# A change to a kernel

A Trainium2 kernel in Tile. Each change is traced through the code before it is run; then its result is given, and at the end why.

## The inputs

From the reference program:

~~~python
D_MODEL = 4096
BATCH = 1
SEQ = 256
DEPTH = 1
D_MIX = D_MODEL
RWKV_W = D_MIX // 2
CONV_W = D_MIX - RWKV_W
HEAD_SIZE = 64
N_HEADS = RWKV_W // HEAD_SIZE
LORA_W = 96
LORA_A = 96
CONV_K = 31
NORM_EPS = 1e-6
LN_EPS = 1e-5
GN_EPS = 1e-5 * HEAD_SIZE
SHIFT_COLS = 3 * RWKV_W + LORA_W + LORA_A
IN_COLS = SHIFT_COLS + RWKV_W + 2 * CONV_W + CONV_W
kernel_name = "hybrid_rwkv7_conformer_parallel"
_first_inputs = setup_inputs
_narrow_inputs = setup_inputs
~~~

The reference program's inputs, by name, type and shape:

~~~text
x: float32 [1, 256, 4096]
norm_pre_g: float32 [4096]
w_in: float32 [4096, 14528]
mu_shift: float32 [6336]
w0: float32 [2048]
w_lora_up: float32 [96, 2048]
a0: float32 [2048]
a_lora_up: float32 [96, 2048]
k_k: float32 [2048]
k_a: float32 [2048]
r_k: float32 [32, 64]
lnx_g: float32 [2048]
lnx_b: float32 [2048]
conv_w: float32 [31, 2048]
conv_b: float32 [2048]
cln_g: float32 [2048]
cln_b: float32 [2048]
w_pw2: float32 [2048, 2048]
b_pw2: float32 [2048]
w_out: float32 [4096, 4096]
norm_post_g: float32 [4096]
~~~

## The kernel

This version passes the check below. Parts that the changes do not touch are left out, as marked.

~~~python
from contextlib import ExitStack
import numpy as np
import concourse.bass as bass
import concourse.tile as tile
from concourse import mybir
from concourse._compat import with_exitstack
F32 = mybir.dt.float32
F32R = mybir.dt.float32r
AF = mybir.ActivationFunctionType
ALU = mybir.AluOpType
AX = mybir.AxisListType
PSUM = bass.MemoryType.PSUM
DRAM = bass.MemoryType.DRAM
P = 128
T = 256
D = 4096
W = 2048
NK = D // P
LORA = 96
CK = 31
CH = 32
NCH = T // CH
BN = 512
KC = 2
COL = dict(r=0, k=2048, v=4096, low=6144, g=6336, gv=8384, gg=10432, gc=12480)
PT = 2
RL0 = (BN + 2 * LORA) // 2
WARM = 8
SLACK = 0.0
CREDIT = 1500.0
HI_LEAD, LO_LEAD = 4, 3
APART = 4
X_EVERY = 8
MANUAL = {mybir.EngineType.PE, mybir.EngineType.DVE, mybir.EngineType.Activation}
DECAY = float(np.exp(-0.5))
PV = {}
_o = 0
for _n, _w in (("mu", 48), ("w0", 16), ("a0", 16), ("k_k", 16), ("k_a", 16),
               ("r_k", 16), ("lnx_g", 16), ("lnx_b", 16), ("conv_b", 16), ("cln_g", 16),
               ("cln_b", 16), ("conv_w", 16 * CK)):
    PV[_n] = (_o, _o + _w)
    _o += _w
PV_N = _o
CS = {}
_o = 0
for _n, _w in (("ident", 128), ("mask", 128), ("mean", 128), ("rst", NCH * (CH + 1)),
               ("bones", 128), ("eye", 16 * CH)):
    CS[_n] = (_o, _o + _w)
    _o += _w
CS_N = _o
def constants():
    c = np.zeros((P, CS_N), np.float32)
    p = np.arange(P)
    a, b = CS["ident"]
    c[:, a:b] = np.eye(P)
    a, b = CS["mask"]
    s = (p % CH)[:, None]
    j = np.arange(CH)[None, :]
    c[:, a:b] = np.concatenate([j >= s, j > s, j > s, j >= s], axis=1)
    a, b = CS["bones"]
    c[:, a:b] = (p[:, None] // 64) == (p[None, :] // 64)
    a, b = CS["mean"]
    c[:, a:b] = 1.0 / W
    a, b = CS["rst"]
    c[:, a:b] = (np.arange(NCH * (CH + 1)) % (CH + 1) != 0)[None, :]
    a, b = CS["eye"]
    l = np.arange(16)[None, :, None] % 8
    k = np.arange(CH)[None, None, :]
    c[:, a:b] = (k == 4 * l + (p // 32)[:, None, None]).reshape(P, 16 * CH)
    return c
class Meter:
    def __init__(self, eng, cost):
        self.eng = eng
        self.cost = cost
        self.ns = 0.0
    def __getattr__(self, name):
        f = getattr(self.eng, name)
        def g(*args, **kw):
            self.ns += self.cost(name, args, kw)
            return f(*args, **kw)
        return g
def _free(ap):
    n = 1
    for d in ap.shape[1:]:
        n *= d
    return n
def dve_cost(name, args, kw):
    n = _free(kw["in_"] if "in_" in kw else (kw["out"] if "out" in kw else args[0]))
    if name == "reciprocal":
        return 6.3 * n + 70
    if name in ("memset", "tensor_copy"):
        return 0.53 * n + 70
    if name == "scalar_tensor_tensor":
        return 1.04 * n + 130
    return 1.04 * n + 70
_table = [None]
def act_cost(name, args, kw):
    t = kw["func"]
    ns = 0.0
    if t not in (AF.Copy, AF.Identity, AF.Square) and t != _table[0]:
        _table[0] = t
        ns = 1290.0
    ap = sum(not isinstance(kw.get(k, 1.0), float) for k in ("scale", "bias"))
    return 0.84 * _free(kw["out"]) + 90 + 93 * ap + ns
def pe_cost(name, args, kw):
    n = _free(args[0])
    if name == "transpose":
        return 55.0
    if args[1].dtype == F32R:
        return 0.417 * n + 3.0
    return max(1.69 * n, 80.0) if args[1].shape[0] == P else 45.0
class Side:
    def __init__(self, meters, turn):
        self.turn = turn
        self.lanes = {}
        self.meters = meters
        self.base = [-1e9] * len(meters)
    def add(self, lane, gen):
        self.lanes.setdefault(lane, []).append(gen)
    def one(self, lane):
        q = self.lanes.get(lane)
        while q:
            r = next(q[0], "end")
            if r == "end":
                q.pop(0)
                continue
            return r
        return "wait"
    def step(self):
        self.turn()
        pe = self.meters[-1].ns
        for i, m in enumerate(self.meters[:-1]):
            self.base[i] = max(self.base[i], pe - m.ns - CREDIT)
        room = lambda: all(m.ns + b < pe + SLACK for m, b in zip(self.meters[:-1], self.base))
        lanes = sorted(self.lanes)
        while lanes and room():
            lanes = [l for l in lanes if room() and self.one(l) == 0]
    def drain(self, cond):
        while cond():
            self.turn()
            if all([self.one(l) == "wait" for l in sorted(self.lanes)]):
                assert not cond()
    def busy(self):
        return any(self.lanes.values())
@with_exitstack
def hybrid(ctx: ExitStack, tc, a, out):
# ... lines 147 to 149 left out
    vec = Meter(nc.vector, dve_cost)
    pe = Meter(nc.tensor, pe_cost)
    one = ctx.enter_context(tc.tile_pool(name="one", bufs=1))
    wp = ctx.enter_context(tc.tile_pool(name="wp", bufs=3))
    xp = ctx.enter_context(tc.tile_pool(name="xp", bufs=1))
    cvp = ctx.enter_context(tc.tile_pool(name="cvp", bufs=1))
    ptp = ctx.enter_context(tc.tile_pool(name="ptp", bufs=2))
    dr = ctx.enter_context(tc.tile_pool(name="dr", bufs=1, space=DRAM))
    ps_acc = ctx.enter_context(tc.tile_pool(name="ps_acc", bufs=4, space=PSUM))
    ps_tp = ctx.enter_context(tc.tile_pool(name="ps_tp", bufs=2, space=PSUM))
    ps_ch = ctx.enter_context(tc.tile_pool(name="ps_ch", bufs=1, space=PSUM))
    c_dr = dr.tile([4, P, 2, 512], F32, name="c_dr")
    y_dr = dr.tile([8, P, 512], F32, name="y_dr")
    sgc_dr = dr.tile([4, P, 1024], F32, name="sgc_dr")
    rec_dr = dr.tile([2, NCH, P, 4, 4, P], F32, name="rec_dr")
    bv_dr = dr.tile([8, P, 512], F32, name="bv_dr")
    n_dr = dr.tile([8, 4, 8, CH, CH], F32, name="n_dr")
    x_dr = dr.tile([8, 4, 8, CH, CH], F32, name="x_dr")
    cst = one.tile([P, CS["bones"][0]], F32, name="cst")
    pv = one.tile([P, PV_N], F32, name="pv")
    mlow = one.tile([LORA, 2], F32, name="mlow")
    def cs(n):
        return cst[:, CS[n][0]:CS[n][1]]
    def par(n, i):
        return pv[:, PV[n][0] + i:PV[n][0] + i + 1]
    omu = one.tile([P, 48], F32, name="omu")
    oka = one.tile([P, 16], F32, name="oka")
    omlow = one.tile([LORA, 2], F32, name="omlow")
    eps = one.tile([P, 3], F32, name="eps")
    rstd = one.tile([P, 2], F32, name="rstd")
    ss2 = one.tile([P, 2, D // BN], F32, name="ss2")
    lowh = one.tile([LORA, 2, T], F32R, name="lowh")
    lowl = one.tile([LORA, 2, T], F32R, name="lowl")
    bones = one.tile([P, P], F32R, name="bones")
    csum = one.tile([P, T], F32, name="csum")
    ident = cs("ident")
    def load_params():
        nc.sync.dma_start(out=cst, in_=a["cst"][:, 0:CS["bones"][0]])
        rw["bones"] = rw["pool"].tile([P, P], F32, name="c_sq", bufs=1)
        nc.sync.dma_start(out=rw["bones"], in_=a["cst"][:, CS["bones"][0]:CS["bones"][1]])
        nc.sync.dma_start(out=pv, in_=a["pv"])
        nc.sync.dma_start(out=mlow, in_=a["mlow"])
    def derive_params():
        hi_of(bones, rw["bones"])
        mu0, mu1 = PV["mu"]
        vec.tensor_scalar(out=omu, in0=pv[:, mu0:mu1], scalar1=-1.0, scalar2=1.0, op0=ALU.mult, op1=ALU.add)
        k0, k1 = PV["k_a"]
        vec.tensor_scalar(out=oka, in0=pv[:, k0:k1], scalar1=-1.0, scalar2=1.0, op0=ALU.mult, op1=ALU.add)
        vec.tensor_scalar(out=omlow, in0=mlow, scalar1=-1.0, scalar2=1.0, op0=ALU.mult, op1=ALU.add)
    def turn():
        tpn[0] -= tpf[0]
        tpf[0] = 0
# ... lines 202 to 207 left out
    def tp_get(shape):
        tpn[0] += 1
        return ps_tp.tile(shape, F32, name="tp")
    def tp_put():
        tpf[0] += 1
    ptn = [0]
    def pt_get(shape):
        ptn[0] += 1
        return ptp.tile(shape, F32, name="pt")
    def pt_put():
        ptn[0] -= 1
    def pt_wait():
        while ptn[0] >= PT:
            yield "wait"
    def tp_wait():
        while tpn[0] >= 2:
            yield "wait"
    def hi_of(hi, src):
        act(out=hi, in_=src, func=AF.Copy)
    def lo_of(lo, src, hi):
        vec.tensor_tensor(out=lo, in0=src, in1=hi.bitcast(F32), op=ALU.subtract)
    xT_v = a["xT"].rearrange("(kt p) t -> p kt t", p=P)
    xk_v = a["x"].rearrange("(tt p) d -> p tt d", p=P)
    XTAG = ["c_ar", "c_q", "c_bkt", "c_uv"]
    def x_load(i):
        if i < 4:
            st["xc"] = rw["pool"].tile([P, 4, T + 1], F32, name=XTAG[i], bufs=1)
        elif i % 2 == 0:
            st["xc"] = rw["pool"].tile([P, 8, T + 1], F32, name="c_st", bufs=2)
        o = 4 * (i % 2) if i > 3 else 0
        t = st["xc"][:, o:o + 4, :]
        if i == 0:
            for k in range(KC):
                (nc.sync if k else nc.scalar).dma_start(out=t[:, k, :], in_=xT_v[:, k, :])
                load(0, k)
            for k in range(KC):
                load(1, k)
            nc.sync.dma_start(out=t[:, KC:4, :], in_=xT_v[:, KC:4, :])
        else:
            nc.sync.dma_start(out=t, in_=xT_v[:, 4 * i:4 * i + 4, :])
        st["xr", i] = t
    def x_hi(kt):
        act(out=st["lh"][:, kt, :], in_=st["xr", kt // 4][:, kt % 4, 0:T], func=AF.Identity, scale=st["xr", kt // 4][:, kt % 4, T:T + 1])
    def x_lo(kt):
        vec.scalar_tensor_tensor(out=st["ll"][:, kt, :], in0=st["xr", kt // 4][:, kt % 4, 0:T], scalar=st["xr", kt // 4][:, kt % 4, T:T + 1],
                                 in1=st["lh"][:, kt, :].bitcast(F32), op0=ALU.mult, op1=ALU.subtract)
    def x_rows(i):
        t = rw["pool"].tile([P, D // 4], F32, name=("c_y", "t_bk")[i % 2], bufs=1)
        nc.sync.dma_start(out=t, in_=xk_v[:, i // 4, (i % 4) * (D // 4):(i % 4 + 1) * (D // 4)])
        st["xs", i] = t
    def x_sq(i):
        t = st["xs", i]
        act(out=t, in_=t, func=AF.Square, accum_out=ss2[:, i // 4, i % 4:i % 4 + 1])
    def job_rstd():
        s1 = one.tile([P, 2], F32, name="s1")
        vec.tensor_reduce(out=s1, in_=ss2[:, :, 0:4], axis=AX.X, op=ALU.add)
        yield
        act(out=s1, in_=s1, func=AF.Sqrt, scale=1.0 / D, bias=eps[:, 0:1])
        yield
        vec.reciprocal(out=rstd, in_=s1)
        st["rstd"] = True
        yield
    def job_low(pl):
        lowT = rw["pool"].tile([LORA, 2, T], F32, name="t_0", bufs=1)
        yield from tp_wait()
        tp = tp_get([P, 2, T])
        for i in range(2):
            for tt in range(2):
                pe.transpose(tp[0:LORA, i, tt * P:(tt + 1) * P], pl[:, tt, i * LORA:(i + 1) * LORA], ident)
        yield
        for i in range(2):
            act(out=lowT[:, i, :], in_=tp[0:LORA, i, :], func=AF.Identity, scale=omlow[:, i:i + 1])
        yield
        for i in range(2):
# ... lines 282 to 291 left out
        yield
        rw["low"] = True
    MUO = dict(r=0, k=16, v=32)
    def transposes(tp, src, half):
        for q in range(2):
            for tt in range(2):
                c0 = (half * 2 + q) * P
                pe.transpose(tp[:, q, tt * P:(tt + 1) * P], src[:, tt, c0:c0 + P], ident)
    def job_shift(kind, g, pt):
        rp = rw["pool"]
        for half in range(2):
            u = 2 * g + half
            while u >= 2 and not rw.get(("prepd", u - 2)):
                yield "wait"
            dst = rp.tile([P, 2 * T], F32, name="s_" + kind, bufs=2)
# ... lines 307 to 312 left out
            for q in range(2):
                act(out=dv[:, q, :], in_=tp[:, q, :], func=AF.Identity, scale=omu[:, m + q:m + q + 1])
            yield
            for q in range(2):
                vec.scalar_tensor_tensor(out=dv[:, q, 1:], in0=tp[:, q, 0:T - 1], scalar=par("mu", m + q),
                                         in1=dv[:, q, 1:], op0=ALU.mult, op1=ALU.add)
            tp_put()
# ... lines 320 to 323 left out
    HS = [slice(0, 64), slice(64, 128)]
    BS = [slice(0, 32), slice(64, 96)]
    KS = [slice(32, 64), slice(96, 128)]
    VR = (BS, KS)
    UR = (KS, BS)
    DIAG = ((0, 0), (1, 1), (1, 0), (0, 1))
    C1 = CH + 1
    def e2(x):
        return x.rearrange("p (g e) t -> p g e t", e=2)
    def c3(x):
        return x[:, 0:512].rearrange("p (c t) -> p c t", t=CH)
    def hold(t):
        vec.memset(t, 0.0)
    def crossed(out, in_):
        nc.gpsimd.dma_start(out=out[HS[0]], in_=in_[HS[0]])
        for q in range(2):
            nc.gpsimd.dma_start(out=out[HS[1], q * T:(q + 1) * T], in_=in_[HS[1], (1 - q) * T:(2 - q) * T])
    def head_sums(src, tag):
        rp = rw["pool"]
        hi = rp.tile([P, 512], F32R, name="t_1", bufs=1)
        hi_of(hi, src)
        yield
        lo = rp.tile([P, 512], F32R, name=tag, bufs=1)
# ... lines 347 to 350 left out
        sums = tp_get([P, 512])
        pe.matmul(sums, bones, hi, start=True, stop=False)
        pe.matmul(sums, bones, lo, start=False, stop=True)
        yield
        return sums
    def job_prep(u):
        rp = rw["pool"]
        lw = rp.tile([LORA, 2, T], F32, name="t_bk", bufs=1)
        nc.gpsimd.dma_start(out=lw[:, 0, :], in_=a["w_lora_up"][:, u * T:(u + 1) * T])
        nc.gpsimd.dma_start(out=lw[:, 1, :], in_=a["a_lora_up"][:, u * T:(u + 1) * T])
        for _ in range(4):
            yield
        while "low" not in rw:
            yield "wait"
        lwh = rp.tile([LORA, 2, T], F32R, name="t_0", bufs=1)
        lwl = rp.tile([LORA, 2, T], F32R, name="t_1", bufs=1)
# ... lines 367 to 370 left out
        sw = rp.tile([P, 16, C1], F32, name="t_sw", bufs=1)
        vec.memset(sw[:, :, 0:1], 0.0)
        av = rp.tile([P, 512], F32, name="t_a", bufs=1)
        for i in range(2):
            yield from tp_wait()
            z = tp_get([P, 2, T])
            for q in range(2):
                qc = slice(q * P, (q + 1) * P)
                pe.matmul(z[:, q, :], lwh[:, i, qc], lowh[:, i, :], start=True, stop=False)
                pe.matmul(z[:, q, :], lwh[:, i, qc], lowl[:, i, :], start=False, stop=False)
                pe.matmul(z[:, q, :], lwl[:, i, qc], lowh[:, i, :], start=False, stop=True)
            yield
            for q in range(2):
                if i == 0:
                    act(out=sw[:, q * 8:(q + 1) * 8, 1:C1], in_=z[:, q, :].rearrange("p (c t) -> p c t", t=CH),
                        func=AF.Sigmoid, bias=par("w0", u * 2 + q))
                else:
                    act(out=av[:, q * T:(q + 1) * T], in_=z[:, q, :], func=AF.Sigmoid, bias=par("a0", u * 2 + q))
            tp_put()
        yield
        pi_ = rp.tile([P, 16, C1], F32, name="t_pi", bufs=1)
        for q in range(2):
            vec.tensor_tensor_scan(out=pi_[:, q * 8:(q + 1) * 8, :].rearrange("p c t -> p (c t)"),
                                   data0=cs("rst"),
                                   data1=sw[:, q * 8:(q + 1) * 8, :].rearrange("p c t -> p (c t)"),
                                   initial=0.0, op0=ALU.mult, op1=ALU.add)
            yield 0
        while not all((k, u) in rw for k in "krv"):
            yield "wait"
        ks, rs, vs = (rw[(k, u)] for k in "krv")
        ksv = ks.rearrange("p (q t) -> p q t", q=2)
        rsv = rs.rearrange("p (q t) -> p q t", q=2)
        t0 = rp.tile([P, 512], F32, name="t_0", bufs=1)
        t0v = t0.rearrange("p (q t) -> p q t", q=2)
        for q in range(2):
            act(out=t0v[:, q, :], in_=ksv[:, q, :], func=AF.Square, scale=par("k_k", u * 2 + q))
        yield
        pt_ = rp.tile([P, 16, C1], F32, name="t_sw", bufs=1)
        act(out=pt_, in_=pi_, func=AF.Exp, scale=-DECAY)
        yield
        act(out=pi_, in_=pi_, func=AF.Exp, scale=DECAY)
        sp = yield from head_sums(t0, "t_bk")
        t1 = rp.tile([P, 512], F32, name="t_1", bufs=1)
        act(out=t1, in_=sp, func=AF.Sqrt)
        tp_put()
        yield
        vec.tensor_scalar(out=t1, in0=t1, scalar1=1e-12, scalar2=None, op0=ALU.max)
        for q in range(4):
            vec.reciprocal(out=t1[:, q * P:(q + 1) * P], in_=t1[:, q * P:(q + 1) * P])
            yield 0
        kkn = rp.tile([P, 512], F32, name="t_0", bufs=1)
        for q in range(2):
            vec.scalar_tensor_tensor(out=kkn[:, q * T:(q + 1) * T], in0=ksv[:, q, :], scalar=par("k_k", u * 2 + q),
                                     in1=t1[:, q * T:(q + 1) * T], op0=ALU.mult, op1=ALU.mult)
            yield 0
        qd, un = u // 4, u % 4
        if un == 0:
            rw["quad", qd] = dict(pc=rp.tile([P, 4, 16], F32, name="c_pc", bufs=2))
        pc = rw["quad", qd]["pc"][:, un]
        ar = rp.tile([P, 16, 64], F32, name="c_ar", bufs=1)
        qs = rp.tile([P, 2, NCH, 64], F32, name="c_q", bufs=1)
        bkt = rp.tile([P, NCH, 2, 64], F32, name="c_bkt", bufs=1)
        uv = rp.tile([P, NCH, 2, 64], F32, name="c_uv", bufs=1)
        bk = rp.tile([P, NCH, 2, 64], F32, name="t_bk", bufs=1)
        ar4 = ar.rearrange("p (g e) (x t) -> p g (e x) t", e=2, x=2)
        bk8 = bk.rearrange("p (g e) q (x t) -> p g (e q x) t", e=2, x=2)
        vec.tensor_tensor(out=ar4[:, :, 1:3], in0=e2(c3(kkn)), in1=e2(pt_[:, :, 0:CH]), op=ALU.mult)
        yield 0
        kh = rp.tile([P, 512], F32, name="t_1", bufs=1)
        for q in range(2):
            act(out=kh[:, q * T:(q + 1) * T], in_=av[:, q * T:(q + 1) * T], func=AF.Identity,
                scale=par("k_a", u * 2 + q), bias=oka[:, u * 2 + q:u * 2 + q + 1])
        vec.tensor_tensor(out=ar4[:, :, 0::3], in0=e2(c3(rs)), in1=e2(pt_[:, :, 1:C1]), op=ALU.mult)
        yield 0
        for q in range(2):
            nc.gpsimd.dma_start(out=rec_dr[qd, :, :, un, 0, q * 64:q * 64 + 64].rearrange("c p x -> p c x"), in_=ar[:, q * 8:q * 8 + 8, :])
        vec.tensor_tensor(out=kkn, in0=kkn, in1=av, op=ALU.mult)
        yield 0
        for q in range(2):
            qc = slice(q * 8, q * 8 + 8)
            vec.tensor_tensor(out=bk8[:, :, 2 * q + 1:2 * q + 5:3], in0=e2(c3(kkn)[:, qc]), in1=e2(pi_[:, qc, 1:C1]), op=ALU.mult)
        yield
        vec.tensor_tensor(out=kh, in0=kh, in1=ks, op=ALU.mult)
        yield 0
        for q in range(2):
            qc = slice(q * 8, q * 8 + 8)
            vec.tensor_tensor(out=bk8[:, :, 2 * q:2 * q + 6:5], in0=e2(c3(kh)[:, qc]), in1=e2(pi_[:, qc, 1:C1]), op=ALU.mult)
        yield 0
        vec.tensor_copy(out=pc, in_=pt_[:, :, CH])
        yield
        bq = rp.tile([P, 512], F32, name="t_0", bufs=1)
        while tpn[0] > 0:
            yield "wait"
        qp = [tp_get([P, NCH, 64]) for _ in range(2)]
        for c in range(NCH):
            for q, h in DIAG:
                pe.matmul(qp[h][HS[q], c, :], bk[HS[h], c, q, :], ar[HS[h], q * 8 + c, :], start=True, stop=True)
        for q in range(2):
            vec.scalar_tensor_tensor(out=bq[:, q * T:(q + 1) * T], in0=rsv[:, q, :], scalar=par("r_k", u * 2 + q),
                                     in1=kh[:, q * T:(q + 1) * T], op0=ALU.mult, op1=ALU.mult)
        yield
        for h in range(2):
            vec.tensor_tensor(out=e2(qs[:, h]), in0=e2(qp[h]),
                              in1=cs("mask").rearrange("p (e j) -> p e j", e=2).unsqueeze(1).broadcast_to([P, 4, 2, 64]), op=ALU.mult)
            tp_put()
            yield 0
        for y in range(4):
            x = y % 2
            nc.gpsimd.dma_start(out=n_dr[u, y].rearrange("(h g) k j -> k h g j", h=2),
                                in_=qs[y * CH:(y + 1) * CH, :, 1 - x::2, x * CH:(x + 1) * CH])
        rw[("n", u)] = True
        for h in range(2):
            nc.gpsimd.dma_start(out=rec_dr[qd, :, :, un, 1, h * 64:h * 64 + 64].rearrange("c p x -> p c x"), in_=qs[:, h])
        bp = yield from head_sums(bq, "t_sw")
        bv = rp.tile([P, 512], F32, name="c_bv", bufs=1)
        vec.tensor_tensor(out=bv, in0=bp, in1=vs[:, 0:512], op=ALU.mult)
        crossed(bv_dr[u], bv)
        tp_put()
        yield
        for b in range(2):
            yield from tp_wait()
            t = tp_get([P, 4, P])
            for i in range(4):
                pe.transpose(t[:, i, :], bk[:, 4 * b + i].rearrange("p q x -> p (q x)"), ident)
            yield
            act(out=bkt[:, 4 * b:4 * b + 4], in_=t.rearrange("p c (h x) -> p c h x", h=2), func=AF.Copy)
            tp_put()
        for q in range(2):
            act(out=bk[:, 0:4, q, :].rearrange("p g (e t) -> p g e t", e=2), in_=e2(c3(vs)[:, q * 8:q * 8 + 8]), func=AF.Copy)
        yield
        yield from tp_wait()
        t = tp_get([P, 4, P])
        for i in range(4):
            pe.transpose(t[:, i, :], bk[:, i].rearrange("p q x -> p (q x)"), ident)
        yield
        for e in range(2):
            act(out=uv[:, e::2], in_=t.rearrange("p c (h x) -> p c h x", h=2), func=AF.Copy)
        tp_put()
        for i, t in ((2, bkt), (3, uv)):
            nc.gpsimd.dma_start(out=rec_dr[qd, :, :, un, i].rearrange("c p x -> p c x"), in_=t.rearrange("p c h x -> p c (h x)"))
        rw[("prepd", u)] = True
        yield
    def job_inv(pr):
        rp = rw["pool"]
        while ("n", 2 * pr + 1) not in rw or (pr > 1 and not rw.get(("done", pr // 2 - 1))):
            yield "wait"
        xi = rp.tile([P, 2, 8, CH], F32, name="t_x", bufs=1)
# ... lines 518 to 521 left out
        nt = rp.tile([P, 2, CH, CH], F32, name="c_y", bufs=1)
# ... lines 523 to 529 left out
        for k in range(CH - 1):
            l, m = k // 4 + 1, CH - 1 - k
            tm = rp.tile([P, 2, 8, CH], F32, name="c_sq", bufs=1)
            vec.tensor_tensor(out=tm[:, :, 0:l, 0:m], in0=xi[:, :, 0:l, k:k + 1].broadcast_to([P, 2, l, m]),
                              in1=nt[:, :, k:k + 1, k + 1:].broadcast_to([P, 2, l, m]), op=ALU.mult)
            yield 0
            vec.tensor_tensor(out=xi[:, :, 0:l, k + 1:], in0=xi[:, :, 0:l, k + 1:], in1=tm[:, :, 0:l, 0:m], op=ALU.subtract)
# ... lines 537 to 543 left out
        if pr % 2 == 0:
            quad["x"] = rp.tile([P, 4, 8, CH], F32, name="c_x", bufs=1)
        xt = quad["x"][:, pr % 2 * 2:pr % 2 * 2 + 2]
        for y in range(4):
            for un in range(2):
                for h in range(2):
                    nc.gpsimd.dma_start(out=xt[y * CH:(y + 1) * CH, un, h * 4:h * 4 + 4],
                                        in_=x_dr[2 * pr + un, y ^ (2 * h), h * 4:h * 4 + 4].rearrange("g i j -> i g j"))
        for _ in range(15):
# ... lines 553 to 555 left out
    def job_chain(qd):
        rp = rw["pool"]
        while ("prepd", 4 * qd + 3) not in rw or "xt" not in rw["quad", qd]:
            yield "wait"
        d = rw.pop(("quad", qd))
        pc, xt = d["pc"], d["xt"]
        ys = rp.tile([P, 4, 4, 2, 64], F32, name="c_y", bufs=1)
        S = pz = ry = None
        RX, RD = slice(0, 64), slice(64, 128)
        UN = range(4)
        recs = {}
        def fetch(c, half):
            if c < NCH:
                if half == 0:
                    recs[c] = rp.tile([P, 4, 4, 2, 64], F32, name="c_st", bufs=2)
                un = slice(2 * half, 2 * half + 2)
                hold(recs[c][:, 2 * half, 0, 0, 0:1])
                nc.gpsimd.dma_start(out=recs[c][:, un].rearrange("p n i h x -> p (n i h x)"), in_=rec_dr[qd, c, :, un].rearrange("p n i x -> p (n i x)"))
        def swap(x):
            return x.rearrange("p b n x -> p n b x")
        def outputs(c):
            for rows in (slice(0, P),) if c % 2 == 0 else KS:
                vec.tensor_tensor(out=ys[rows, c // 2], in0=swap(pz[rows, :, :, RX]), in1=ry[rows], op=ALU.add)
        for _ in range(8):
            yield
        for half in range(2):
            fetch(0, half)
            yield
            yield
        for _ in range(5):
            yield
        for c in range(NCH):
            vr, ur = VR[c % 2], UR[c % 2]
            ar, qs, bkt, uv = (recs[c][:, :, i] for i in range(4))
            if c > 0:
                outputs(c - 1)
                Sn = rp.tile([P, 4, 2, 64], F32, name="c_s", bufs=2)
                dec = pc[:, :, c - 1::8].unsqueeze(3).broadcast_to([P, 4, 2, 64])
                if S is None:
                    vec.tensor_tensor(out=Sn, in0=swap(pz[:, :, :, RD]), in1=dec, op=ALU.mult)
                else:
                    vec.tensor_tensor(out=Sn, in0=swap(pz[:, :, :, RD]), in1=S, op=ALU.add)
                    vec.tensor_tensor(out=Sn, in0=Sn, in1=dec, op=ALU.mult)
                S = Sn
                yield
                fetch(c + 1, 0)
                yield
                fetch(c + 1, 1)
            else:
                fetch(1, 0)
            pz = ps_ch.tile([P, 2, 4, P], F32, name="pz")
            for n in UN:
                for q, h in DIAG:
                    pe.matmul(pz[HS[q ^ h], h, n, RX], qs[vr[q], n, h, :], uv[vr[q], n, h, :], start=n == 0, stop=S is None and n == 3)
            for n in UN if S is not None else ():
                for q, h in DIAG:
                    pe.matmul(pz[HS[q ^ h], h, n, RX], ar[HS[h], n, q, :], S[HS[h], n, q, :], start=False, stop=n == 3)
            if c == 0:
                fetch(1, 1)
            yield
            ry = rp.tile([P, 4, 2, 64], F32, name="t_x", bufs=1)
            act(out=ry, in_=swap(pz[:, :, :, RX]), func=AF.Copy)
            yield
            for n in UN:
                for q, h in DIAG:
                    pe.matmul(pz[ur[q], h, n, RX], xt[ur[q ^ h], n, h * 4 + c // 2, :], ry[ur[q ^ h], n, h, :], start=True, stop=True)
            yield
            act(out=uv[ur[0]], in_=swap(pz[ur[0], :, :, RX]), func=AF.Copy, scale=-1.0)
            vec.tensor_scalar(out=uv[ur[1]], in0=swap(pz[ur[1], :, :, RX]), scalar1=-1.0, scalar2=None, op0=ALU.mult)
            yield
            for n in UN if c < NCH - 1 else ():
                for q, h in DIAG:
                    pe.matmul(pz[HS[h], q, n, RD], bkt[HS[q], n, h, :], uv[HS[q], n, h, :], start=True, stop=True)
            for n in UN:
                for q, h in DIAG:
                    ro, k0 = (KS, CH) if c % 2 else (HS, 0)
                    pe.matmul(pz[ro[q ^ h], h, n, RX], qs[ur[q], n, h, k0:], uv[ur[q], n, h, :], start=True, stop=True)
            yield
        outputs(NCH - 1)
        bvs = rp.tile([P, 4, 512], F32, name="c_st", bufs=2)
        for n in UN:
            nc.gpsimd.dma_start(out=bvs[:, n], in_=bv_dr[4 * qd + n])
        yield 0
        mv = rp.tile([P, 2, 32], F32, name="c_mv", bufs=1)
        mn, vr = mv[:, 0], mv[:, 1]
        y3 = ys.rearrange("p c n h x -> p (c n h) x")
        for b in range(4):
            sl = slice(b * 8, b * 8 + 8)
            vec.tensor_reduce(out=mn[:, sl], in_=y3[:, sl, :], axis=AX.X, op=ALU.add)
            yield 0
        vec.tensor_scalar(out=mn, in0=mn, scalar1=1.0 / 64, scalar2=None, op0=ALU.mult)
        for b in range(4):
            sl = slice(b * 8, b * 8 + 8)
            yb = y3[:, sl, :]
            vec.tensor_tensor(out=yb, in0=yb, in1=mn[:, sl].unsqueeze(2).broadcast_to([P, 8, 64]), op=ALU.subtract)
            yield
            yield
            sq = rp.tile([P, 8, 64], F32, name="c_sq", bufs=1)
            act(out=sq, in_=yb, func=AF.Square)
            yield
            vec.tensor_reduce(out=vr[:, sl], in_=sq, axis=AX.X, op=ALU.add)
            yield 0
        yield
        act(out=vr, in_=vr, func=AF.Sqrt, scale=1.0 / 64, bias=eps[:, 2:3])
        yield
        yield
        vec.reciprocal(out=vr, in_=vr)
        for b in range(4):
            sl = slice(b * 8, b * 8 + 8)
            yb = y3[:, sl, :]
            vec.tensor_tensor(out=yb, in0=yb, in1=vr[:, sl].unsqueeze(2).broadcast_to([P, 8, 64]), op=ALU.mult)
            yield 0
        yield
        for n in UN:
            u = 4 * qd + n
            yo = bvs[:, n].rearrange("p (c t) -> p c t", t=CH)
            yield from tp_wait()
            t = tp_get([P, 4, P])
            for i in range(4):
                pe.transpose(t[:, i, :], ys[:, i, n].rearrange("p h x -> p (h x)"), ident)
            yield
            for q in range(2):
                sl = slice(q * 8, q * 8 + 8)
                vec.scalar_tensor_tensor(out=yo[:, sl, :].rearrange("p (g e) t -> p g (e t)", e=2), in0=t[:, :, q * 64:q * 64 + 64],
                                         scalar=par("lnx_g", u * 2 + q), in1=yo[:, sl, :].rearrange("p (g e) t -> p g (e t)", e=2),
                                         op0=ALU.mult, op1=ALU.add)
            tp_put()
            crossed(y_dr[u], bvs[:, n])
        rw[("done", qd)] = True
        yield
    def job_conv(j, u):
        for half in range(2):
# ... lines 688 to 694 left out
            for q in range(2):
                up = cvp.tile([P, CK - 1 + T], F32, name="up", bufs=3)
                vec.memset(up[:, 0:CK - 1], 0.0)
                act(out=up[:, CK - 1:], in_=tp[:, q, :], func=AF.Copy)
                ups.append(up)
            tp_put()
            yield
            c0 = j * 4 + half * 2
            c = cvp.tile([P, 2, T], F32, name="cw", bufs=2)
            for q in range(2):
                ct = c0 + q
                vec.tensor_scalar(out=c[:, q, :], in0=ups[q][:, 0:T], scalar1=par("conv_w", ct * CK), scalar2=par("conv_b", ct),
                                  op0=ALU.mult, op1=ALU.add)
            yield 0
            for k in range(1, CK):
                for q in range(2):
                    ct = c0 + q
                    vec.scalar_tensor_tensor(out=c[:, q, :], in0=ups[q][:, k:k + T], scalar=par("conv_w", ct * CK + k),
                                             in1=c[:, q, :], op0=ALU.mult, op1=ALU.add)
                    yield 0
            if c0 == 0:
                vec.tensor_tensor(out=csum, in0=c[:, 0, :], in1=c[:, 1, :], op=ALU.add)
            else:
                for q in range(2):
                    vec.tensor_tensor(out=csum, in0=csum, in1=c[:, q, :], op=ALU.add)
            nc.gpsimd.dma_start(out=c_dr[j, :, half], in_=c.rearrange("p q t -> p (q t)"))
    def job_ln():
        yield from open_conv()
        cp = cv["pool"]
        c = cp.tile([P, 16, T], F32, name="c_c")
# ... lines 725 to 729 left out
        m = tp_get([P, T])
        pe.matmul(m, cs("mean"), csum, start=True, stop=True)
        yield
        for b in range(4):
            sl = c[:, 4 * b:4 * b + 4, :]
            vec.tensor_tensor(out=sl, in0=sl, in1=m.unsqueeze(1).broadcast_to([P, 4, T]), op=ALU.subtract)
            yield 0
        tp_put()
        yield
        s4 = cp.tile([P, 4, T], F32, name="ln_t", bufs=2)
        act(out=s4, in_=c[:, 0:4, :], func=AF.Square)
        for b in range(1, 4):
            sq = cp.tile([P, 4, T], F32, name="ln_q", bufs=1)
# ... lines 743 to 745 left out
            yield
        cv["sq"] = True
        vec.tensor_tensor(out=s4[:, 0:2, :], in0=s4[:, 0:2, :], in1=s4[:, 2:4, :], op=ALU.add)
        vec.tensor_tensor(out=csum, in0=s4[:, 0, :], in1=s4[:, 1, :], op=ALU.add)
# ... lines 750 to 752 left out
        m = tp_get([P, T])
        pe.matmul(m, cs("mean"), csum, start=True, stop=True)
        yield
        r = cp.tile([P, T], F32, name="ln_r", bufs=1)
# ... lines 757 to 763 left out
        chl = cp.tile([P, 2, 16, T], F32R, name="chl", bufs=1)
        st["ch"] = chl
        for b in range(4):
            sl = c[:, 4 * b:4 * b + 4, :]
            vec.tensor_tensor(out=sl, in0=sl, in1=r.unsqueeze(1).broadcast_to([P, 4, T]), op=ALU.mult)
            yield
            yield
            for i in range(4):
                ct = 4 * b + i
                act(out=c[:, ct, :], in_=c[:, ct, :], func=AF.Silu, scale=par("cln_g", ct), bias=par("cln_b", ct))
                yield
            hi_of(chl[:, 0, 4 * b:4 * b + 4, :], sl)
            yield
            yield
            lo_of(chl[:, 1, 4 * b:4 * b + 4, :], sl, chl[:, 0, 4 * b:4 * b + 4, :])
            cv["chk"] = 4 * b + 4
            yield
    def job_gate(j, sg):
        yield from open_conv()
        cp = cv["pool"]
        if j == 0:
            cv["m"] = cp.tile([P, 16, T], F32, name="c_m")
# ... lines 786 to 789 left out
        yl = cp.tile([P, 2, 2, T], F32, name="ln_q", bufs=1)
# ... lines 791 to 807 left out
    def job_mixr():
        st["mh"] = xp.tile([P, NK, T], F32R, name="lh")
        st["ml"] = xp.tile([P, NK, T], F32R, name="ll")
        for b in range(8):
            sl = slice(2 * b, 2 * b + 2)
            hi_of(st["mh"][:, sl, :], cv["m"][:, sl, :])
            yield
            lo_of(st["ml"][:, sl, :], cv["m"][:, sl, :], st["mh"][:, sl, :])
            cv["mix"].update((2 * b, 2 * b + 1))
            yield
# ... lines 818 to 847 left out
    def ev_r0(acc):
        yield from pt_wait()
        st["r0"] = pt_get([P, 2, BN])
        for tt in range(2):
            act(out=st["r0"][:, tt, 0:RL0], in_=acc[tt], func=AF.Copy, scale=rstd[:, tt:tt + 1])
            yield
    def ev_low(acc):
        yield from pt_wait()
        pl = pt_get([P, 2, 2 * LORA])
        for tt in range(2):
            act(out=st["r0"][:, tt, RL0:BN], in_=acc[tt][:, 0:BN - RL0], func=AF.Copy, scale=rstd[:, tt:tt + 1])
            act(out=pl[:, tt, :], in_=acc[tt][:, BN - RL0:RL0], func=AF.Copy, scale=rstd[:, tt:tt + 1])
            yield
        side.add("1", job_shift("r", 0, st["r0"]))
        side.add("1", job_low(pl))
    def ev_gc(j):
        def f(acc):
            yield from pt_wait()
            sg = pt_get([P, 2, BN])
            for tt in range(2):
                act(out=sg[:, tt, :], in_=acc[tt], func=AF.Silu, scale=rstd[:, tt:tt + 1])
                yield
            nc.gpsimd.dma_start(out=sgc_dr[j], in_=sg.rearrange("p a b -> p (a b)"))
            pt_put()
        return f
    def open_conv():
        while not rw.get(("done", 1)):
            yield "wait"
        if "pool" not in cv:
            for _ in range(5):
                yield
        if "pool" not in cv:
            rw["ctx"].close()
            cv["pool"] = ctx.enter_context(tc.tile_pool(name="cp", bufs=1))
    def ev_gg(j):
        def f(acc):
            yield from pt_wait()
            sg = pt_get([P, 2, BN])
            for tt in range(2):
                act(out=sg[:, tt, :], in_=acc[tt], func=AF.Sigmoid, scale=rstd[:, tt:tt + 1])
                yield
            cv["sg"] = sg
        return f
    def ev_gv(j):
        def f(acc):
            sg = cv["sg"]
            for tt in range(2):
                vec.scalar_tensor_tensor(out=sg[:, tt, :], in0=acc[tt], scalar=rstd[:, tt:tt + 1], in1=sg[:, tt, :],
                                         op0=ALU.mult, op1=ALU.mult)
                yield
            side.add("5", job_conv(j, sg))
            if j == 3:
                side.add("5", job_ln())
        return f
    def ev_g(j):
        def f(acc):
            yield from pt_wait()
            sg = pt_get([P, 2, BN])
            for tt in range(2):
                act(out=sg[:, tt, :], in_=acc[tt], func=AF.Silu, scale=rstd[:, tt:tt + 1])
                yield
            side.add("2", job_gate(j, sg))
            if j == 3:
                side.add("2", job_mixr())
        return f
    def pre_pw(j):
        cp = cv["pool"]
        sg = cp.tile([P, 2, BN], F32, name="ln_t", bufs=2)
        nc.gpsimd.dma_start(out=sg.rearrange("p a b -> p (a b)"), in_=sgc_dr[j])
        bb = cp.tile([P, BN], F32, name="bb", bufs=2)
        nc.gpsimd.dma_start(out=bb, in_=a["b_pw2"][0:1, j * BN:(j + 1) * BN].broadcast_to([P, BN]))
        cv["pw", j] = (sg, bb)
    def ev_pw(j):
        def f(acc):
            sg, bb = cv["pw", j]
            yield from pt_wait()
            yc = pt_get([P, 2, BN])
            for tt in range(2):
                vec.tensor_tensor(out=yc[:, tt, :], in0=acc[tt], in1=bb, op=ALU.add)
                vec.tensor_tensor(out=yc[:, tt, :], in0=yc[:, tt, :], in1=sg[:, tt, :], op=ALU.mult)
                yield
            side.add("2", job_mixc(j, yc))
        return f
    NB = D // BN
    def pre_out(j):
        cp = cv["pool"]
        gb = cp.tile([P, BN], F32, name="bb", bufs=2)
        nc.gpsimd.dma_start(out=gb, in_=a["norm_post_g"][0:1, j * BN:(j + 1) * BN].broadcast_to([P, BN]))
        cv["go", j] = gb
    def out_tile(j, acc, tt, mid=None):
        gb = cv["go", j]
        junk = tp_get([P, BN])
        act(out=junk, in_=acc[tt], func=AF.Square, accum_out=ss2[:, tt, j:j + 1])
        tp_put()
        if mid:
            mid()
        vec.tensor_tensor(out=cv["o"][:, tt, j * BN:(j + 1) * BN], in0=acc[tt], in1=gb, op=ALU.mult)
    def ev_out(j):
        def f(acc):
            if j == 0:
                cv["o"] = cv["pool"].tile([P, 2, D], F32, name="chl", bufs=1)
            if j == NB - 2:
                cv["xr"] = []
                for q in range(2):
                    t = cv["pool"].tile([P, D], F32, name="c_c" if q else "c_m")
# ... lines 953 to 961 left out
    def finish(tt, acc):
        s2 = one.tile([P, 1], F32, name="s2")
        r2 = one.tile([P, 1], F32, name="r2")
        def root():
            vec.tensor_reduce(out=s2, in_=ss2[:, tt], axis=AX.X, op=ALU.add)
            act(out=s2, in_=s2, func=AF.Sqrt, scale=1.0 / D, bias=eps[:, 0:1])
        out_tile(NB - 1, acc, tt, root)
        vec.reciprocal(out=r2, in_=s2)
# ... lines 970 to 976 left out
    blocks = []
    def add(w, cols, nk, lhs, ev, pre=None):
        blocks.append(dict(w=w, cols=cols, n=sum(n for _, n in cols), nk=nk, lhs=lhs, ev=ev, pre=pre))
    X = lambda: (st["lh"], st["ll"])
    CHL = lambda: (st["ch"][:, 0], st["ch"][:, 1])
    MX = lambda: (st["mh"], st["ml"])
# ... lines 983 to 1004 left out
    for bi, k0 in head + [(bi, k0) for bi, b in enumerate(blocks[2:], 2) for k0 in range(0, b["nk"], KC)]:
# ... lines 1006 to 1008 left out
    st["lh"] = xp.tile([P, NK, T], F32R, name="lh")
    st["ll"] = xp.tile([P, NK, T], F32R, name="ll")
    st["warm"] = one.tile([P, 1], F32, name="warm")
    rw["ctx"] = ExitStack()
    rw["pool"] = rw["ctx"].enter_context(tc.tile_pool(name="rp", bufs=1))
    raws, his, los = {}, {}, {}
    def load(i, kk=None):
        if i >= len(chunks):
            return
        bi, k0 = chunks[i]
        b = blocks[bi]
        t = raws[i] if kk else wp.tile([P, KC, b["n"]], F32, name="wr", bufs=4)
# ... lines 1021 to 1029 left out
    def w_hi(s):
# ... lines 1031 to 1035 left out
        if bi == len(blocks) - 1 and k in KEEP:
            pool, tag, n = KEEP[k]
            t = (cv["pool"] if pool else ptp).tile([P, 2, BN], F32R, name=tag, bufs=n)
            his[s], los[s] = t[:, 0], t[:, 1]
        else:
            his[s] = wp.tile([P, blocks[bi]["n"]], F32R, name="wh", bufs=5)
        hi_of(his[s], raws[i][:, kk, :])
    def w_lo(s):
        if s >= len(slots):
            return
        bi, k, i, kk = slots[s]
        if bi == 0:
            x_lo(k)
        if s not in los:
            los[s] = wp.tile([P, blocks[bi]["n"]], F32R, name="wl", bufs=5)
        lo_of(los[s], raws[i][:, kk, :], his[s])
    def mm(acc, tt, b, k, hi, lo, start, stop):
        lh, ll = b["lhs"]()
        ts = slice(tt * P, (tt + 1) * P)
        pe.matmul(acc[tt], lh[:, k, ts], hi, start=start, stop=False)
        pe.matmul(acc[tt], lh[:, k, ts], lo, start=False, stop=False)
        pe.matmul(acc[tt], ll[:, k, ts], hi, start=False, stop=stop)
    HOLD = 22
    KEEP = {22: (1, "ln_t", 2), 23: (1, "ln_t", 2), 24: (1, "ln_q", 1), 25: (0, "pt", 2), 26: (0, "pt", 2)}
    held = []
    HL, LL, RL = HI_LEAD, LO_LEAD, 5
    with tc.manual_schedule(engines=MANUAL):
        x_load(0)
        warm = ptp.tile([P, 512], mybir.dt.bfloat16, name="pt")
# ... lines 1065 to 1069 left out
        junk = ps_tp.tile([P, 512], F32, name="tp")
# ... lines 1071 to 1082 left out
        for s, (bi, k, i, kk) in enumerate(slots):
# ... lines 1084 to 1097 left out
            if k == 0:
                if b["pre"]:
                    b["pre"]()
                b["acc"] = [ps_acc.tile([P, b["n"]], F32, name="acc") for _ in range(2)]
# ... lines 1102 to 1136 left out
def kernel(**inputs):
# ... lines 1138 to 1142 left out
    for n, v in arrays.items():
        aps[n] = nc.dram_tensor("in_" + n, v.shape, mybir.dt.from_np(v.dtype), kind="ExternalInput").ap()
    out = nc.dram_tensor("out_0", (T, D), F32, kind="ExternalOutput").ap()
# ... lines 1146 to 1151 left out
    def cols(v):
        return v.reshape(-1, P).T
# ... lines 1154 to 1166 left out
~~~

## The check

Each version is built for the chip and then run in the instruction-level simulator with its race detector on. The run must end, and the outputs must be finite and agree with the reference within bounds. A version can fail by a data race, a semaphore race, a deadlock, NaN or inf, wrong values, a read of memory that it has not written, or a refusal by the build. The simulator fills memory that was never written with NaN and refuses most reads of bytes that still belong to an earlier tile. Tile gives a tile its slot at its first write; tiles of one tag take their slots in the order in which the code first writes them, while other ready work may be reordered; a deadlock over slots is found when the kernel is built.

## Change 1, to the kernel above

~~~diff
--- before.py
+++ after.py
@@ -56,7 +56,7 @@
     a, b = CS["mask"]
     s = (p % CH)[:, None]
     j = np.arange(CH)[None, :]
-    c[:, a:b] = np.concatenate([j >= s, j > s, j > s, j >= s], axis=1)
+    c[:, a:b] = np.concatenate([j >= s, j > s, j >= s, j > s], axis=1)
     a, b = CS["bones"]
     c[:, a:b] = (p[:, None] // 64) == (p[None, :] // 64)
     a, b = CS["mean"]
@@ -327,7 +327,10 @@
     VR = (BS, KS)
     UR = (KS, BS)
     DIAG = ((0, 0), (1, 1), (1, 0), (0, 1))
+    BKX = [[slice(2 * q, 2 * q + 6, 5) for q in range(2)], [slice(2 * q + 1, 2 * q + 5, 3) for q in range(2)]]
     C1 = CH + 1
+    def side_of(u):
+        return u // 2 % 2
     def e2(x):
         return x.rearrange("p (g e) t -> p g e t", e=2)
     def c3(x):
@@ -434,13 +437,15 @@
         bk = rp.tile([P, NCH, 2, 64], F32, name="t_bk", bufs=1)
         ar4 = ar.rearrange("p (g e) (x t) -> p g (e x) t", e=2, x=2)
         bk8 = bk.rearrange("p (g e) q (x t) -> p g (e q x) t", e=2, x=2)
-        vec.tensor_tensor(out=ar4[:, :, 1:3], in0=e2(c3(kkn)), in1=e2(pt_[:, :, 0:CH]), op=ALU.mult)
+        sd = side_of(u)
+        inner, outer = slice(1, 3), slice(0, 4, 3)
+        vec.tensor_tensor(out=ar4[:, :, outer if sd else inner], in0=e2(c3(kkn)), in1=e2(pt_[:, :, 0:CH]), op=ALU.mult)
         yield 0
         kh = rp.tile([P, 512], F32, name="t_1", bufs=1)
         for q in range(2):
             act(out=kh[:, q * T:(q + 1) * T], in_=av[:, q * T:(q + 1) * T], func=AF.Identity,
                 scale=par("k_a", u * 2 + q), bias=oka[:, u * 2 + q:u * 2 + q + 1])
-        vec.tensor_tensor(out=ar4[:, :, 0::3], in0=e2(c3(rs)), in1=e2(pt_[:, :, 1:C1]), op=ALU.mult)
+        vec.tensor_tensor(out=ar4[:, :, inner if sd else outer], in0=e2(c3(rs)), in1=e2(pt_[:, :, 1:C1]), op=ALU.mult)
         yield 0
         for q in range(2):
             nc.gpsimd.dma_start(out=rec_dr[qd, :, :, un, 0, q * 64:q * 64 + 64].rearrange("c p x -> p c x"), in_=ar[:, q * 8:q * 8 + 8, :])
@@ -448,13 +453,13 @@
         yield 0
         for q in range(2):
             qc = slice(q * 8, q * 8 + 8)
-            vec.tensor_tensor(out=bk8[:, :, 2 * q + 1:2 * q + 5:3], in0=e2(c3(kkn)[:, qc]), in1=e2(pi_[:, qc, 1:C1]), op=ALU.mult)
+            vec.tensor_tensor(out=bk8[:, :, BKX[1 - sd][q]], in0=e2(c3(kkn)[:, qc]), in1=e2(pi_[:, qc, 1:C1]), op=ALU.mult)
         yield
         vec.tensor_tensor(out=kh, in0=kh, in1=ks, op=ALU.mult)
         yield 0
         for q in range(2):
             qc = slice(q * 8, q * 8 + 8)
-            vec.tensor_tensor(out=bk8[:, :, 2 * q:2 * q + 6:5], in0=e2(c3(kh)[:, qc]), in1=e2(pi_[:, qc, 1:C1]), op=ALU.mult)
+            vec.tensor_tensor(out=bk8[:, :, BKX[sd][q]], in0=e2(c3(kh)[:, qc]), in1=e2(pi_[:, qc, 1:C1]), op=ALU.mult)
         yield 0
         vec.tensor_copy(out=pc, in_=pt_[:, :, CH])
         yield
@@ -470,14 +475,15 @@
                                      in1=kh[:, q * T:(q + 1) * T], op0=ALU.mult, op1=ALU.mult)
         yield
         for h in range(2):
-            vec.tensor_tensor(out=e2(qs[:, h]), in0=e2(qp[h]),
-                              in1=cs("mask").rearrange("p (e j) -> p e j", e=2).unsqueeze(1).broadcast_to([P, 4, 2, 64]), op=ALU.mult)
+            for e in range(2):
+                vec.tensor_tensor(out=qs[:, h, e::2], in0=qp[h][:, e::2],
+                                  in1=cs("mask")[:, CH * (e ^ sd):CH * (e ^ sd) + 64].unsqueeze(1).broadcast_to([P, 4, 64]), op=ALU.mult)
             tp_put()
             yield 0
         for y in range(4):
             x = y % 2
             nc.gpsimd.dma_start(out=n_dr[u, y].rearrange("(h g) k j -> k h g j", h=2),
-                                in_=qs[y * CH:(y + 1) * CH, :, 1 - x::2, x * CH:(x + 1) * CH])
+                                in_=qs[y * CH:(y + 1) * CH, :, (1 - x) ^ sd::2, x * CH:(x + 1) * CH])
         rw[("n", u)] = True
         for h in range(2):
             nc.gpsimd.dma_start(out=rec_dr[qd, :, :, un, 1, h * 64:h * 64 + 64].rearrange("c p x -> p c x"), in_=qs[:, h])
@@ -496,7 +502,12 @@
             act(out=bkt[:, 4 * b:4 * b + 4], in_=t.rearrange("p c (h x) -> p c h x", h=2), func=AF.Copy)
             tp_put()
         for q in range(2):
-            act(out=bk[:, 0:4, q, :].rearrange("p g (e t) -> p g e t", e=2), in_=e2(c3(vs)[:, q * 8:q * 8 + 8]), func=AF.Copy)
+            vq = c3(vs)[:, q * 8:q * 8 + 8]
+            if sd == 0:
+                act(out=bk[:, 0:4, q, :].rearrange("p g (e t) -> p g e t", e=2), in_=e2(vq), func=AF.Copy)
+            else:
+                for e in range(2):
+                    act(out=bk[:, 0:4, q, CH * (1 - e):CH * (2 - e)], in_=vq[:, e::2], func=AF.Copy)
         yield
         yield from tp_wait()
         t = tp_get([P, 4, P])
@@ -563,6 +574,8 @@
         S = pz = ry = None
         RX, RD = slice(0, 64), slice(64, 128)
         UN = range(4)
+        SIDES = ((0, slice(0, 2)), (1, slice(2, 4)))
+        PAIRS = (0, 2, 1, 3)
         recs = {}
         def fetch(c, half):
             if c < NCH:
@@ -574,8 +587,12 @@
         def swap(x):
             return x.rearrange("p b n x -> p n b x")
         def outputs(c):
-            for rows in (slice(0, P),) if c % 2 == 0 else KS:
-                vec.tensor_tensor(out=ys[rows, c // 2], in0=swap(pz[rows, :, :, RX]), in1=ry[rows], op=ALU.add)
+            if c % 2 == 0:
+                vec.tensor_tensor(out=ys[:, c // 2], in0=swap(pz[:, :, :, RX]), in1=ry, op=ALU.add)
+            else:
+                for sd, nn in SIDES:
+                    for rows in VR[1 - sd]:
+                        vec.tensor_tensor(out=ys[rows, c // 2, nn], in0=swap(pz[rows, :, nn, RX]), in1=ry[rows, nn], op=ALU.add)
         for _ in range(8):
             yield
         for half in range(2):
@@ -585,7 +602,7 @@
         for _ in range(5):
             yield
         for c in range(NCH):
-            vr, ur = VR[c % 2], UR[c % 2]
+            vrs, urs = ([R[(c + n // 2) % 2] for n in UN] for R in (VR, UR))
             ar, qs, bkt, uv = (recs[c][:, :, i] for i in range(4))
             if c > 0:
                 outputs(c - 1)
@@ -604,32 +621,39 @@
             else:
                 fetch(1, 0)
             pz = ps_ch.tile([P, 2, 4, P], F32, name="pz")
-            for n in UN:
-                for q, h in DIAG:
-                    pe.matmul(pz[HS[q ^ h], h, n, RX], qs[vr[q], n, h, :], uv[vr[q], n, h, :], start=n == 0, stop=S is None and n == 3)
-            for n in UN if S is not None else ():
-                for q, h in DIAG:
-                    pe.matmul(pz[HS[q ^ h], h, n, RX], ar[HS[h], n, q, :], S[HS[h], n, q, :], start=False, stop=n == 3)
+            for nn in (UN[0:2], UN, UN[2:4]):
+                for n in nn:
+                    for q, h in DIAG:
+                        o = pz[HS[q ^ h], h, n, RX]
+                        if nn != UN:
+                            pe.matmul(o, qs[vrs[n][q], n, h, :], uv[vrs[n][q], n, h, :], start=n == 0, stop=n == 3)
+                        elif S is not None:
+                            pe.matmul(o, ar[HS[h], n, q, :], S[HS[h], n, q, :], start=False, stop=False)
+                if nn == UN and S is None:
+                    yield
             if c == 0:
                 fetch(1, 1)
             yield
             ry = rp.tile([P, 4, 2, 64], F32, name="t_x", bufs=1)
             act(out=ry, in_=swap(pz[:, :, :, RX]), func=AF.Copy)
             yield
-            for n in UN:
+            for n in PAIRS:
+                ur = urs[n]
                 for q, h in DIAG:
                     pe.matmul(pz[ur[q], h, n, RX], xt[ur[q ^ h], n, h * 4 + c // 2, :], ry[ur[q ^ h], n, h, :], start=True, stop=True)
             yield
-            act(out=uv[ur[0]], in_=swap(pz[ur[0], :, :, RX]), func=AF.Copy, scale=-1.0)
-            vec.tensor_scalar(out=uv[ur[1]], in0=swap(pz[ur[1], :, :, RX]), scalar1=-1.0, scalar2=None, op0=ALU.mult)
+            for sd, nn in SIDES:
+                ur = urs[2 * sd]
+                act(out=uv[ur[0], nn], in_=swap(pz[ur[0], :, nn, RX]), func=AF.Copy, scale=-1.0)
+                vec.tensor_scalar(out=uv[ur[1], nn], in0=swap(pz[ur[1], :, nn, RX]), scalar1=-1.0, scalar2=None, op0=ALU.mult)
             yield
             for n in UN if c < NCH - 1 else ():
                 for q, h in DIAG:
                     pe.matmul(pz[HS[h], q, n, RD], bkt[HS[q], n, h, :], uv[HS[q], n, h, :], start=True, stop=True)
-            for n in UN:
+            for n in PAIRS:
+                ur, ro, k0 = urs[n], vrs[n], CH * ((c + n // 2) % 2)
                 for q, h in DIAG:
-                    ro, k0 = (KS, CH) if c % 2 else (HS, 0)
-                    pe.matmul(pz[ro[q ^ h], h, n, RX], qs[ur[q], n, h, k0:], uv[ur[q], n, h, :], start=True, stop=True)
+                    pe.matmul(pz[ro[q ^ h], h, n, RX], qs[ur[q], n, h, k0:k0 + CH], uv[ur[q], n, h, :], start=True, stop=True)
             yield
         outputs(NCH - 1)
         bvs = rp.tile([P, 4, 512], F32, name="c_st", bufs=2)
@@ -675,10 +699,13 @@
                 pe.transpose(t[:, i, :], ys[:, i, n].rearrange("p h x -> p (h x)"), ident)
             yield
             for q in range(2):
-                sl = slice(q * 8, q * 8 + 8)
-                vec.scalar_tensor_tensor(out=yo[:, sl, :].rearrange("p (g e) t -> p g (e t)", e=2), in0=t[:, :, q * 64:q * 64 + 64],
-                                         scalar=par("lnx_g", u * 2 + q), in1=yo[:, sl, :].rearrange("p (g e) t -> p g (e t)", e=2),
-                                         op0=ALU.mult, op1=ALU.add)
+                yq = yo[:, q * 8:q * 8 + 8, :]
+                if side_of(u) == 0:
+                    yq = [(yq.rearrange("p (g e) t -> p g (e t)", e=2), t[:, :, q * 64:q * 64 + 64])]
+                else:
+                    yq = [(yq[:, e::2], t[:, :, q * 64 + CH * (1 - e):q * 64 + CH * (2 - e)]) for e in range(2)]
+                for o, i in yq:
+                    vec.scalar_tensor_tensor(out=o, in0=i, scalar=par("lnx_g", u * 2 + q), in1=o, op0=ALU.mult, op1=ALU.add)
             tp_put()
             crossed(y_dr[u], bvs[:, n])
         rw[("done", qd)] = True
~~~

### Trace

1. The diff, hunk by hunk.
- `constants`: the mask blocks become A, B, A, B (A is `j >= s`, B is `j > s`); before they were A, B, B, A.
- `BKX`, `side_of`: slices of `bk8`; `sd` is 0 for u = 0, 1, 4, 5 and 1 for u = 2, 3, 6, 7.
- `ar4` writes: the kkn and r halves swap when `sd` is 1.
- `bk8` writes: the b and k halves swap likewise.
- Mask multiply: two instructions per `h`, reading `qp[h]` (PSUM tag `tp`) and a 64-column mask window.
- `n_dr` DMA: chunk parity `(1 - x) ^ sd`.
- `vs` copy into `bk`: halves swapped for `sd` 1.
- `job_chain`: `SIDES`, `PAIRS`; `outputs` per side; `vrs`, `urs` per `n`; all `RX` matmuls into `pz` reordered; `uv` evacuation per side; last matmul group narrowed to 32 rows.
- Final scaling: halves of `t` swapped for side 1.

2. Layout of `ar` and `bk`. The `ar4` index is `2e + x`. For `sd` 0, kkn lands at 1, 2, so an even chunk holds [r, a] and an odd chunk [a, r]. For `sd` 1, `slice(0, 4, 3)` gives 0, 3: even [a, r], odd [r, a]. The `bk8` index is `4e + 2q + x`. `BKX[0][q]` gives 2q, 2q+5; `BKX[1][q]` gives 2q+1, 2q+4. For `sd` 0 an even chunk holds [k, b]; for `sd` 1 it holds [b, k]. All eight indices are written on both sides, and the layout parity is `e ^ sd` in both tiles.

3. Mask. Is the window right for each parity? At parity 0 it is columns 0:64, [A, B], the old first half. At parity 1 it is columns 32:96, which in A, B, A, B is [B, A], the old second half. Inclusive falls on the r columns and strict on the a columns. Both operands are [P, 4, 64], with one PSUM input.

4. `n_dr`. The b-against-a block sits at x = 1 for parity 0 and x = 0 for parity 1, so layout parity is `1 - x` and `e = (1 - x) ^ sd`, as written. The lines of `job_inv` that read `n_dr` and write `x_dr` are left out. In the printed part `xt[y * CH:...]` keeps `y % 2`, so the rows with x hold the inverse for parity `1 - x`. The chain reads `xt[ur[q ^ h], n, h * 4 + c // 2]` with `ur = UR[(c + n // 2) % 2]`: parity 0 gives KS (x = 1). Since `n // 2` equals `side_of(4 * qd + n)`, the two match.

5. `uv`. For `sd` 1, `vq[:, e::2]` goes to columns `CH * (1 - e)`, so the even chunk's v lands on KS rows after the transpose. At c = 0, n = 2 `vrs` is `VR[1]` = KS, which agrees.

6. Banks of `pz`. The tile is [P, 2, 4, 128] fp32, 4096 bytes per partition, so index `h` selects one 2 KiB bank. In the first group the output is `pz[HS[q ^ h], h, n, RX]`, and the operands start at partition `vrs[n][q]`, which fixes the row tile. Take c = 0:
- n = 0, 1 (BS): q = 0 is row 0, q = 1 is row 64. (0,0) writes bank 0 partitions 0:64; (1,0) writes bank 0 partitions 64:128; (1,1) bank 1 partitions 0:64; (0,1) bank 1 partitions 64:128.
- n = 2, 3 (KS): the same four bank and partition pairs, now from rows 32 and 96.

Before the change every 32-row matmul of this group into bank 0 partitions 0:64 came from one row tile. Now rows 0 and 32 both write it.

7. Is that ordered? The Trainium skill, page "PSUM — Partial Sum Buffer", states that different row tiles may not access one bank at the same time, that software must synchronise them, and that two TensorE writes from different row tiles of one tiling mode into one bank and quadrant raise the collision error or give wrong sums. The Trainium skill, page "TensorE: Matmul & The Clock Gate", states that matmuls start and end in program order, yet those on different row groups run concurrently, a few nanoseconds apart. Issue order therefore does not separate them, and Tile gives two TensorE instructions queue order only.

8. What stands between n = 1 and n = 2? At c = 0, `S is None`, so `elif S is not None` emits nothing and only `if nn == UN and S is None: yield` remains. A `yield` returns to the Python driver. Other matmuls may be emitted in the gap, but no semaphore is tied to it. The n = 2 matmuls read `recs[0]` slots 2:4, from `fetch(0, 1)`, so a DMA semaphore precedes them. That semaphore tracks the DMA and says nothing about completion of the n = 1 matmuls. For c = 1 to 7 sixteen 64-row `ar`·`S` matmuls lie between, again by queue order alone. At c = 0, `pz[HS[0], 0, 1, RX]` from row 0 and `pz[HS[0], 0, 2, RX]` from row 32 share bank 0, quadrants 0 and 1, in the same 32-row mode, with nothing ordering completion against start.

9. Written-bits. `start=n == 0` clears all four bank halves at n = 0. For c ≥ 1: n = 0, 1 write `qs`·`uv`, then `ar`·`S` adds; n = 2, 3 find clear bits, so `ar`·`S` overwrites and `qs`·`uv` adds. The `RD` columns are read into `Sn` before the new `pz`. The sums come out right.

10. Second group, order 0, 2, 1, 3, c even. Side 0 (KS): (0,0) row 32 to bank 0 quadrant 1; (1,0) row 96 to quadrant 3; (1,1) row 32 to bank 1 quadrant 3; (0,1) row 96 to bank 1 quadrant 1. Side 1 (BS) uses rows 0, 64 and quadrants 0, 2. Each bank and quadrant has one row tile. The last group is alike: output on `vrs[n][q ^ h]`, operands on `urs[n][q]`, sides on disjoint quadrants. `k0` picks columns 0:32 at parity 0 and 32:64 at parity 1, the r columns.

11. `outputs`. For even c all rows are added; rows outside `vrs` still hold the inverse product and `ry` is fully written, so the surplus is finite. For odd c, side 0 takes `VR[1]` = KS and side 1 takes `VR[0]` = BS, which are `vrs` at odd c and replace the surplus. Both inputs start on the same `rows`. Side 1 thus has the even chunk in the upper half, and the final hunk reads e = 0 from `q * 64 + CH`, consistent.

12. `uv` evacuation. ScalarE and VectorE read `pz` on `ur[0]` and `ur[1]`, now twice each; same-bank pairs of two engines within a tensor are serialised by Tile. No tile, tag or pool size changes, and `tp_put()` counts stay.

13. Weighing. The layout swap is consistent in steps 2 to 5 and 9 to 12, so wrong values are unlikely. The one open fault is step 8: writes from rows 0 and 32 (and 64 and 96) into the same bank and quadrants of `pz`, separated only by a `yield`, first met at c = 0 of `job_chain(0)`. Intervening matmuls or the DMA semaphore could hide it in time, but no printed line orders the pair. The forecast is a PSUM bank conflict reported as a data race.

Verdict before the run: it fails with a data race (chance of passing: 36 in 100).

### Result

The version failed with a data race.

~~~text
PsumBankConflict: PSUM bank conflict (core 0): PE WRITE(pz_6906) and the earlier PE WRITE(pz_6906) both use PSUM bank 6, partitions 0-31, and nothing orders them: the earlier instruction is PE instruction #3161 and engine PE is only synchronized with PE instructions through #3132. PSUM collision: two Tensor Engine matmuls from different row tiles (stationary operands at SBUF partitions 0 and 32, tiling mode 32x64) write the same PSUM bank quadrant (partitions 0-63 and 0-63) without ordering. The PE array runs different row tiles of one tiling mode concurrently; on trn2 this is NRT error 1004 (PSUM_COLLISION) at 4 or more fp32 columns per matmul and silently wrong sums at 1-2 columns.
Prior Instruction I-6911 :  PE Matmult out=[dt.float32@pz_6906_set+128:[[1024, 64], [1, 64]]] in=[dt.float32@c_st_6737_set+896:[[2048, 32], [1, 64]], dt.float32@c_st_6737_set+640:[[2048, 32], [1, 64]]] start_tensor_calc=False stop_tensor_calc=False tile_size=(32, 64) tile_position=(0, 0) 
Current Instruction I-6930 :  PE Matmult wait:S[DMASW5_49]>=256 out=[dt.float32@pz_6906_set+256:[[1024, 64], [1, 64]]] in=[dt.float32@c_st_6737_set+66944:[[2048, 32], [1, 64]], dt.float32@c_st_6737_set+66688:[[2048, 32], [1, 64]]] start_tensor_calc=False stop_tensor_calc=False tile_size=(32, 64) tile_position=(32, 0) 
~~~

## Trying a fix

Step 8 found this. I-6911 is n = 1 at `pz` column 128, row tile 0; I-6930 is n = 2 at column 256, row tile 32, in bank 6. Its DMASW5_49 wait orders only the fetch; PE is synchronized through #3132, not #3161. Chunks 1 to 7 need the same ordering.

~~~diff
--- before.py
+++ after.py
@@ -622,20 +622,16 @@
                 fetch(1, 0)
             pz = ps_ch.tile([P, 2, 4, P], F32, name="pz")
-            for nn in (UN[0:2], UN, UN[2:4]):
-                for n in nn:
+            ry = rp.tile([P, 4, 2, 64], F32, name="t_x", bufs=1)
+            for sd, nn in SIDES:
+                for n in UN[nn]:
                     for q, h in DIAG:
-                        o = pz[HS[q ^ h], h, n, RX]
-                        if nn != UN:
-                            pe.matmul(o, qs[vrs[n][q], n, h, :], uv[vrs[n][q], n, h, :], start=n == 0, stop=n == 3)
-                        elif S is not None:
-                            pe.matmul(o, ar[HS[h], n, q, :], S[HS[h], n, q, :], start=False, stop=False)
-                if nn == UN and S is None:
-                    yield
-            if c == 0:
-                fetch(1, 1)
-            yield
-            ry = rp.tile([P, 4, 2, 64], F32, name="t_x", bufs=1)
-            act(out=ry, in_=swap(pz[:, :, :, RX]), func=AF.Copy)
-            yield
+                        pe.matmul(pz[HS[q ^ h], h, n, RX], qs[vrs[n][q], n, h, :], uv[vrs[n][q], n, h, :], start=n % 2 == 0, stop=S is None and n % 2 == 1)
+                for n in UN[nn] if S is not None else ():
+                    for q, h in DIAG:
+                        pe.matmul(pz[HS[q ^ h], h, n, RX], ar[HS[h], n, q, :], S[HS[h], n, q, :], start=False, stop=n % 2 == 1)
+                if c == 0 and sd == 1:
+                    fetch(1, 1)
+                act(out=ry[:, nn], in_=swap(pz[:, :, nn, RX]), func=AF.Copy)
+                yield
             for n in PAIRS:
                 ur = urs[n]
~~~

Each side now finishes its sums and `ry` copies them out of both banks before the other side starts. The copy waits for side 0's matmuls, and side 1's first write waits for the copy under same-bank serialization. `start` at n = 2 clears bits only after side 0 is read. The plain yields stay two per chunk and no tile grows. The remaining risks are shifted emission against left-out driver code and a conflict hidden in the later groups, which step 10 finds disjoint. Chance of passing: 84 in 100.

The patched version passed the check.

The run confirms that the patched version passes the check; it was not run on a chip. The patch cures the fault: side 1's first write waits for side 0's `ry` copy. In return, side 1's matmuls of this group wait for a copy that the change made only after all of them, and the change's order of this group is given up. "The plain yields stay two per chunk" holds for the rewritten lines at c = 1 to 7, and is false at c = 0, where those lines of the failing version had three. No run tested whether "Chunks 1 to 7 need the same ordering".

## Why change 1 failed

The rule comes from the message and from the Trainium skill, page "PSUM — Partial Sum Buffer": matmuls from different row tiles of one tiling mode must not write one bank quadrant unordered. Before the change one `vr` served every `n` of a chunk, so within this group the 32-row matmuls into each bank half came from one row tile. At 64 columns an overlap gives error 1004; whether the instructions emitted during the `yield` prevent the overlap on a chip is unsettled.

The trace in hindsight. Step 8 decided it, building on steps 6 and 7. The result settles the doubt of step 13 for the check: neither the gap nor the DMA wait counts as ordering. Step 4 rested on left-out lines of `job_inv`; the patched version keeps that layout and passes, which supports steps 2 to 5 and 10 to 12 in the simulator. Whether the sixteen `ar` matmuls at c = 1 to 7 separate the pair is not run, and neither is the accumulation order of step 9, which the patch replaces with one accumulation group per side.

To carry over. When a change makes the start partition of small matmul operands depend on a loop index, list row tile, tiling mode, bank and output quadrants for every matmul into the shared PSUM tile. Two row tiles of one mode on one bank quadrant are not ordered by program order, a `yield` or a wait on a DMA whose issuing engine had not waited, directly or through other engines, for the first matmul.
